# A change to a kernel

A Trainium2 kernel in Tile for eight cores. Each change is traced through the code before it is run; then its result is given, and at the end why.

## The inputs

From the reference program:

~~~python
D_MODEL = 1024
BATCH = 1
SEQ = 1024
DEPTH = 2
CHUNK = 64
EPS = 1e-6
NEG_INF = -1e30
Q_BLOCK = 128
N_MIXERS = 4
GROUP_W = D_MODEL // N_MIXERS
D_MIX = N_MIXERS * GROUP_W
HEAD_DIM = 64
POOL_WINDOWS = (2, 4, 8, 16)
N_POOL_GROUPS = len(POOL_WINDOWS)
POOL_GROUP = GROUP_W // N_POOL_GROUPS
CA_HEADS = GROUP_W // HEAD_DIM
CA_LEFT_CHUNKS = 8
CA_MAX_REL = 256
CA_REL_SIZE = CHUNK + CA_MAX_REL
SA_HEADS = GROUP_W // HEAD_DIM
IDX_HEADS = 8
IDX_DIM = 64
TOPK_MAX = 256
MLA_HEADS = 4
MLA_NOPE = 64
MLA_ROPE = 32
MLA_V = GROUP_W // MLA_HEADS
Q_LORA = 256
KV_LORA = 128
ROPE_BASE = 10000.0
T5_BUCKETS = 32
T5_MAX_DIST = 128
D_FF = -(-8 * D_MODEL // (3 * 256)) * 256
IN_NAMES = tuple(n for n, _ in IN_SPLITS)
IN_OFFSETS = tuple(int(o) for o in np.cumsum([w for _, w in IN_SPLITS])[:-1])
IN_WIDTH = sum(w for _, w in IN_SPLITS)
kernel_name = 'hybrid_parallel_head_group_streaming_encoder'
_drawn_inputs = setup_float32
def setup_float32(seed: int = 0) -> dict:
    key = jax.random.key(0)
    ks = jax.random.split(key, 24)
    f32 = jnp.float32
    def nrm(k, shape, s):
        return jax.random.normal(k, shape, f32) * s
    def gain(k, shape):
        return 1.0 + 0.05 * jax.random.normal(k, shape, f32)
    L = DEPTH
    return {
        'x': nrm(ks[0], (BATCH, SEQ, D_MODEL), 1.0),
        'c': nrm(ks[1], (BATCH, D_MODEL), 1.0),
        't5_table': nrm(ks[2], (T5_BUCKETS, SA_HEADS), 0.5),
        'w_mod': nrm(ks[3], (L, D_MODEL, 6 * D_MODEL), 0.5 * D_MODEL ** -0.5),
        'b_mod': nrm(ks[4], (L, 6 * D_MODEL), 0.02),
        'g_mix': gain(ks[5], (L, D_MODEL)),
        'w_in': nrm(ks[6], (L, D_MODEL, IN_WIDTH), D_MODEL ** -0.5),
        'pool_w': nrm(ks[7], (L, N_POOL_GROUPS, POOL_GROUP, POOL_GROUP), POOL_GROUP ** -0.5),
        'pool_scale': 1.0 + 0.1 * jax.random.normal(ks[8], (L, GROUP_W), f32),
        'ca_rel': nrm(ks[9], (L, CA_HEADS, CA_REL_SIZE), 0.5),
        'mla_g_cq': gain(ks[10], (L, Q_LORA)),
        'mla_g_ckv': gain(ks[11], (L, KV_LORA)),
        'mla_w_uq': nrm(ks[12], (L, Q_LORA, MLA_HEADS, MLA_NOPE + MLA_ROPE), Q_LORA ** -0.5),
        'mla_w_ukv': nrm(ks[13], (L, KV_LORA, MLA_HEADS, MLA_NOPE + MLA_V), KV_LORA ** -0.5),
        'g_group': gain(ks[14], (L, D_MIX)),
        'w_out': nrm(ks[15], (L, D_MIX, D_MODEL), D_MIX ** -0.5),
        'g_ffn': gain(ks[16], (L, D_MODEL)),
        'ffn_w1': nrm(ks[17], (L, D_MODEL, D_FF), D_MODEL ** -0.5),
        'ffn_w3': nrm(ks[18], (L, D_MODEL, D_FF), D_MODEL ** -0.5),
        'ffn_w2': nrm(ks[19], (L, D_FF, D_MODEL), D_FF ** -0.5),
        'g_final': gain(ks[20], (D_MODEL,)),
    }
def setup_float32(seed=0):
    import zlib
    import numpy as np
    out = dict(_drawn_inputs(seed))
    spreads = {}
    factors = {'pool_scale': 2.856, 'mla_g_cq': 8.0, 'mla_g_ckv': 4.849, 'g_ffn': 2.81}
    for name, (base, spread) in spreads.items():
        noise = np.random.default_rng([zlib.crc32(name.encode()), seed]).standard_normal(out[name].shape)
        drawn = base * np.exp(spread * noise) if base else spread * noise
        out[name] = jnp.asarray(drawn.astype(out[name].dtype))
    for name, factor in factors.items():
        out[name] = (out[name] * factor).astype(out[name].dtype)
    return out
def setup_inputs():
    return {k: jnp.asarray(v).astype(jnp.bfloat16) for k, v in setup_float32(0).items()}
~~~

## The kernel

This version passes the check below. Parts that the changes do not touch are left out, as marked.

~~~python
import math
import numpy as np
import concourse.bass as bass
from concourse import mybir
from concourse.expressions_rust import smax, smin
from concourse.libnrt import PhysicalAddress, get_dma_mask_from_physical, logical_to_physical_core_id
from concourse.kernels.custom_comms.mesh import tile_mesh_allgather_device
BF = mybir.dt.bfloat16
F16 = mybir.dt.float16
F32 = mybir.dt.float32
A = mybir.AluOpType
ACT = mybir.ActivationFunctionType
AX = mybir.AxisListType
NEG = -1.0e30
RG = [list(range(8))]
EPS = 1e-6
TOPK = 256
N_BISECT = 13
L = 2
DFF = 2816
T5_EDGES = (1, 2, 3, 4, 5, 6, 7, 8, 12, 16, 23, 32, 46, 64, 91)
POOL0, CAQ0, CAK0, CAV0, SAQ0 = 0, 256, 512, 768, 1024
SAK0, SAV0, IQ0, IK0, IW0 = 1280, 1344, 1408, 1920, 1984
CQ0, CKV0, KR0 = 1992, 2248, 2376
X_CAK, X_CAV = 0, 256
X_CKV, X_CKVT, X_KRT = 0, 128, 256
X_SAV, X_SAK, X_U = 0, 64, 192
def input_shard_spec():
    return {"x": (None, ("core_a", "core_b", "hbm"), None)}
def _bucket(rel):
    n = np.abs(rel)
    b = np.zeros_like(n)
    for e in T5_EDGES:
        b += n >= e
    return b + np.where(rel > 0, 16, 0)
def _tables():
# ... lines 37 to 48 left out
    half = 16
# ... lines 50 to 52 left out
    cosT = np.tile(np.concatenate([c, c], 0), (4, 1))
    sinT = np.tile(np.concatenate([-s, s], 0), (4, 1))
# ... lines 55 to 64 left out
    powr = np.tile(powr.reshape(1, -1), (128, 1)).astype(np.float32)
    return dict(maskT=maskT, oh=oh, cam=cam, rope=rope, rc=rc, halo=halo, powr=powr,
                ident=np.eye(128, dtype=np.float32))
def _to_bf16(a):
    import ml_dtypes
    return np.ascontiguousarray(a).astype(ml_dtypes.bfloat16)
def kernel(tc, ins, outs):
    nc = tc.nc
    out = outs[0]
    V, S, P, T, D = nc.vector, nc.scalar, nc.gpsimd, nc.tensor, nc.sync
# ... lines 75 to 83 left out
    scr_ca = nc.dram_tensor("scr_ca", [8, 768], BF)
    scr_t5 = nc.dram_tensor("scr_t5", [4, 1152], BF)
# ... lines 86 to 88 left out
    with es:
# ... lines 90 to 96 left out
        NSLOT = 7
        es.enter_context(tc.manual_schedule())
        uo = {}
        def place(top, grp):
            for nm, nb in grp:
                uo[nm] = top
                top += nb
            return top
# ... lines 105 to 112 left out
        def ut(shape, dt, tag, nm, bufs=1):
            return up_.tile(shape, dt, tag=tag, bufs=bufs, offset=uo[tag], name=nm)
        def wslot(shape, nm):
            return wp.tile(shape, BF, tag="w", bufs=NSLOT, name=nm)
        def zt(shape, nm, dt=F32):
            return psZ.tile(shape, dt, tag="z", name=nm)
        def st_(shape, nm):
            return psS.tile(shape, F32, tag="s", name=nm)
        def lnexp():
            S.preload_act_table_set("natural_log_exp_and_others")
# ... lines 123 to 126 left out
        R = tmp1[0:8, 2176:3456]
# ... lines 128 to 130 left out
        c8 = ap.tile([8, 128], BF, name="c8")
        S.dma_start(out=c8[:], in_=ins["c"][0, :].rearrange("(a p) -> a p", p=128))
# ... lines 133 to 135 left out
        idb = cp.tile([128, 128], BF, name="idb")
        S.dma_start(out=idb[:], in_=d_id[:, :])
        S.preload_act_table_set("silu_and_others")
        vn1 = tmp2[:, 4096:4224]
        S.dma_start(out=xnat, in_=ins["x"][0, :, :])
# ... lines 141 to 145 left out
        def win_tiles(l):
            return {nm: ut([128, 8, n], BF, "w" + nm, f"w{nm}{l}") for nm, n in (("A2", 256), ("A1", 328), ("BK", 256), ("BV", 256), ("Q", 256), ("B2", 416), ("S", 384), ("U", 256))}
        def wsrc(l, c0, c1):
            return ins["w_in"][l, :, c0:c1].rearrange("(k p) c -> p k c", p=128)
        def load_winA1(l, t):
            D.dma_start(out=t["A1"][:], in_=wsrc(l, 1664, 1992))
        def load_win1(l, t):
            D.dma_start(out=t["A2"][:], in_=wsrc(l, 1408, 1664))
            D.dma_start(out=t["BK"][:], in_=wsrc(l, 512, 768))
            D.dma_start(out=t["BV"][:], in_=wsrc(l, 768, 1024))
        def load_winQ(l, t):
            D.dma_start(out=t["Q"][:], in_=wsrc(l, 256, 512))
        def load_win2(l, t):
            D.dma_start(out=t["B2"][:], in_=wsrc(l, 1992, 2408))
        def load_win3(l, t):
            D.dma_start(out=t["S"][:], in_=wsrc(l, 1024, 1408))
            D.dma_start(out=t["U"][:], in_=wsrc(l, 0, 256))
        wins = {0: win_tiles(0)}
        load_winA1(0, wins[0])
        rope = cp.tile([128, 2, 128], F32, name="rope")
        wukv = cp.tile([128, L, 4, 128], BF, name="wukv")
        onesb = cp.tile([128, 128], BF, name="onesb")
        V.memset(onesb[:], 1.0)
        meanb = cp.tile([128, 128], BF, name="meanb")
        V.memset(meanb[:], 1.0 / 1024)
        zb = cp.tile([128, 128], BF, name="zb")
        V.memset(zb[:], 0.0)
        nhalf = cp.tile([128, 1], F32, name="nhalf")
        V.memset(nhalf[:], -0.5)
        epst = cp.tile([128, 1], F32, name="epst")
        V.memset(epst[:], EPS)
        lnsc = cp.tile([128, 1], F32, name="lnsc")
        V.memset(lnsc[:], -0.5 * math.log(96.0))
        pwb = cp.tile([128, L, 2, 128], BF, name="pwb")
        P.memset(pwb[:], 0.0)
        ukT = []
        for l in range(L):
            a = cp.tile([128, 4, 128], BF, name=f"ukT{l}")
            P.memset(a[:], 0.0)
            ukT.append(a)
        qz = cp.tile([128, 4, 128], F16, name="qz")
        P.memset(qz[:], 0.0)
        qrz = cp.tile([128, 4, 128], F16, name="qrz")
        P.memset(qrz[:], 0.0)
        c8s = ap.tile([8, 128], BF, name="c8s")
        S.activation(c8s[:], c8[:], ACT.Silu)
        lnexp()
        S.dma_start(out=car, in_=ins["ca_rel"].rearrange("l h n -> (l h) n"))
        t5 = ap.tile([32, 4], BF, name="t5")
        halo = cp.tile([128, 1], F32, name="halo")
        powr = cp.tile([128, 2 * N_BISECT], F32, name="powr")
        cam = cp.tile([128, 640], BF, name="cam")
        id16 = cp.tile([128, 128], F16, name="id16")
# ... lines 199 to 201 left out
        cT = cp.tile([128, 8], BF, name="cT")
        V.tensor_copy(cT[:], pc[:])
        sq0 = ap.tile([128, 8, 128], BF, tag="sq", name="sq")
        ss0 = ap.tile([128, 2], F32, name="ss0")
        x8 = xnat.rearrange("p (k c) -> p k c", k=8)
        S.activation(sq0[:, 0:4, :], x8[:, 0:4, :], ACT.Square, accum_out=ss0[:, 0:1])
        V.tensor_tensor_reduce(out=sq0[:, 4:8, :], in0=x8[:, 4:8, :], in1=x8[:, 4:8, :], scale=1.0 / 1024, scalar=EPS, op0=A.mult,
                               op1=A.add, accum_out=ss0[:, 1:2])
        S.activation(ss0[:, 0:1], ss0[:, 0:1], ACT.Ln, bias=ss0[:, 1:2], scale=1.0 / 1024)
        S.activation(ss0[:, 0:1], ss0[:, 0:1], ACT.Exp, scale=-0.5)
        xn0 = ap.tile([128, 8, 128], F16, tag="hx", bufs=2, name="xn0")
        V.tensor_scalar(xn0[:], x8, ss0[:, 0:1], None, op0=A.mult)
        pxn = [psT.tile([128, 4, 128], F16, tag="t", name=f"pxn{q}") for q in range(2)]
        xT = cp.tile([128, 8, 128], F32, name="xT")
# ... lines 216 to 219 left out
        m1s = ap.tile([128, 2], F32, name="m1s")
# ... lines 221 to 223 left out
        m1 = cp.tile([128, 8, 2], F32, name="m1")
# ... lines 225 to 235 left out
        rcn = cp.tile([128, 2, 128], F32, name="rcn")
        mask = cp.tile([128, 1024], BF, name="mask")
        def late_loads():
            load_winQ(0, wins[0])
            D.dma_start(out=scr_ca[:, :], in_=R[:, bass.ds(smin(pid, 4) * 128, 768)])
            D.dma_start(out=mask[:], in_=d_mask[:, bass.ds((7 - pid) * 128, 1024)])
            D.dma_start(out=powr[:], in_=d_pow[:, :])
            D.dma_start(out=rope[:], in_=d_rope[:, :, bass.ds(pid * 128, 128)])
            D.dma_start(out=cam[:], in_=d_cam[bass.ds(pid, 1), :, :].rearrange("a p c -> (a p) c"))
            D.dma_start(out=wukv[:].rearrange("p l h d -> p l (h d)"), in_=ins["mla_w_ukv"].rearrange("l p h d -> p l (h d)"))
        def load_wuq(l, t):
            D.dma_start(out=t, in_=ins["mla_w_uq"][l].rearrange("(k p) h d -> p k (h d)", p=128))
        def load_pwb(l):
            for e in range(2):
                D.dma_start(out=pwb[64 * e:64 * e + 64, l, :, 64 * e:64 * e + 64],
                            in_=ins["pool_w"][l].rearrange("(g e) c d -> e c g d", e=2)[e])
# ... lines 252 to 266 left out
        vec = cp.tile([128, 162], F32, name="vec")
        V.tensor_copy(vec[:, 0:128], pv[:, 0, :])
        def vec2():
            pv2 = psT.tile([128, 34], BF, tag="t", name="pv2")
            T.transpose(pv2[:], vn2, idb[0:34, 0:34])
            V.tensor_copy(vec[:, 128:162], pv2[:])
        def v_bmod(l, i):
            return vec[:, 48 * l + 8 * i:48 * l + 8 * i + 8]
        def v_gmix(l):
            return vec[:, 96 + 8 * l:104 + 8 * l]
        def v_gffn(l):
            return vec[:, 112 + 8 * l:120 + 8 * l]
        def v_ggrp(l, t):
            return vec[:, 128 + 8 * l + t:129 + 8 * l + t]
        v_gfin = vec[:, 144:152]
        def v_psc(l, t):
            return vec[:, 152 + 2 * l + t:153 + 2 * l + t]
        def v_gcq(l, t):
            return vec[:, 156 + 2 * l + t:157 + 2 * l + t]
        def v_gckv(l):
            return vec[:, 160 + l:161 + l]
        mask16 = cp.tile([128, 1024], BF, name="mask16")
        modv = cp.tile([128, L, 6, 8], F32, name="modv")
        coefA = cp.tile([128, L, 2, 8], F32, name="coefA")
        def make_coef(l, i):
            g = v_gmix(l) if i == 0 else v_gffn(l)
            V.scalar_tensor_tensor(out=coefA[:, l, i, :], in0=modv[:, l, 3 * i + 1, :], scalar=1.0, in1=g,
                                   op0=A.add, op1=A.mult)
        def rstd_bcast(sqs, n, dim, bias=0.0, nm="", dt=F32):
            ps = zt([128, 128], f"ss{nm}")
            for q, sq in enumerate(sqs):
                T.matmul(ps[:], onesb[:], sq, start=q == 0, stop=q == len(sqs) - 1)
            r = ap.tile([128, 128], F32, name="rstd", bufs=2)
            S.activation(r[:], ps[:], ACT.Ln, bias=epst[:, 0:1], scale=1.0 / dim)
            if dt == F32:
                S.activation(r[:], r[:], ACT.Exp, bias=bias, scale=-0.5)
                return r
            r16 = ap.tile([128, 128], dt, name="rstd16", bufs=2)
            S.activation(r16[:], r[:], ACT.Exp, bias=bias, scale=-0.5)
            return r16
        zwide = zb[:].unsqueeze(1).to_broadcast([128, 4, 128])
        def warm(j, n, w=4):
            for _ in range(n):
                T.matmul(j[:, 0:w, :], zb[:], zwide[:, 0:w, :], start=True, stop=True)
        def residual(ps, l, gi, nwarm):
            sq = ap.tile([128, 8, 128], BF, tag="sq", name="sq")
            pss = zt([128, 128], "ssr")
            j = zt([128, 4, 128], "warm")
            for t in range(8):
                if ps is not None:
                    V.scalar_tensor_tensor(out=xT[:, t, :], in0=ps(t), scalar=modv[:, l, gi, t:t + 1],
                                           in1=xT[:, t, :], op0=A.mult, op1=A.add)
                S.activation(sq[:, t, :], xT[:, t, :], ACT.Square)
                if ps is not None:
                    warm(j, 1, 1)
                T.matmul(pss[:], meanb[:], sq[:, t, :], start=t == 0, stop=t == 7)
            warm(j, nwarm)
            r16 = ap.tile([128, 128], F16, name="rstd16", bufs=2)
            r = ap.tile([128, 128], F32, name="rstd", bufs=2)
            S.activation(r[:], pss[:], ACT.Ln, bias=epst[:, 0:1])
            S.activation(r16[:], r[:], ACT.Exp, scale=-0.5)
            return r16
        def layernorm_T(l, i, r16):
            if r16 is None:
                h = ap.tile([128, 8, 128], F16, tag="hx", bufs=2, name="hT")
                for k in range(4):
                    V.tensor_scalar(h[:, k, :], pxn[0][:, k, :], coefA[:, 0, 0, k:k + 1], modv[:, 0, 0, k:k + 1], op0=A.mult, op1=A.add)
                    S.activation(h[:, 4 + k, :], pxn[1][:, k, :], ACT.Identity, bias=modv[:, 0, 0, 4 + k:5 + k],
                                 scale=coefA[:, 0, 0, 4 + k:5 + k])
                return h
            xa = ap.tile([128, 8, 128], F16, tag="hx", bufs=2, name="xa")
            h = ap.tile([128, 8, 128], F16, tag="hx", bufs=2, name="hT")
            for hh in range(2):
                V.tensor_tensor(xa[:, 4 * hh:4 * hh + 4, :], xT[:, 4 * hh:4 * hh + 4, :],
                                coefA[:, l, i, 4 * hh:4 * hh + 4].unsqueeze(2).to_broadcast([128, 4, 128]), op=A.mult)
            for a, b in ((0, 4), (4, 8)):
                V.tensor_tensor(xa[:, a:b, :], xa[:, a:b, :], r16[:].unsqueeze(1).to_broadcast([128, b - a, 128]), op=A.mult)
                for k in range(a, b):
                    if k % 2:
                        S.activation(h[:, k, :], xa[:, k, :], ACT.Identity, bias=modv[:, l, 3 * i, k:k + 1])
                    else:
                        V.tensor_scalar(h[:, k, :], xa[:, k, :], modv[:, l, 3 * i, k:k + 1], None, op0=A.add)
            return h
        def build_t5():
            for q in range(3):
                p5 = zt([4, 384], f"p5{q}")
                T.matmul(p5[:], t5[:], ohs[:, q * 384:(q + 1) * 384], start=True, stop=True)
                S.activation(r5[:, q * 384:(q + 1) * 384], p5[:], ACT.Copy)
        def load_t5():
            D.dma_start(out=scr_t5[:, :], in_=r5)
            src = scr_t5[:, :]
            for hp in range(2):
                D.dma_start(out=bts[hp], in_=bass.AP(src.tensor, 2304 * hp, [[1, 128], [1152, 2], [1, 1024]]))
        def finish_t5(hp):
            if hp == 0:
                state["b5"] = cp.tile([128, 4, 1024], BF, name="b5")
            P.tensor_copy(state["b5"][:, 2 * hp:2 * hp + 2, :], bts[hp][:, :, ::-1])
        def load_cabias(l):
            if l == 0:
                bc = bc0
            else:
                bc = ap.tile([128, 4, 640], BF, tag="E2a", name="bc")[:]
                src = scr_ca[:, :]
                D.dma_start(out=bc, in_=bass.AP(src.tensor, 4 * 768 * l, [[1, 128], [768, 4], [1, 640]]))
            bcm = ap.tile([128, 4, 640], BF, name="bcm")
            def half(q):
                for h in (2 * q, 2 * q + 1):
                    P.tensor_tensor(bcm[:, h, :], bc[:, h, ::-1], cam[:], op=A.add)
            return bcm, half
        wq = []
        def make_wq(l, raw):
            a = cp.tile([128, 2, 512], BF, name=f"wq{l}")
            src = raw.rearrange("p k (h d) -> p k h d", h=4)
            P.tensor_copy(a[:, :, 0:256].rearrange("p k (h d) -> p k h d", h=4), src[:, :, :, 0:64])
            P.tensor_copy(a[:, :, 256:384].rearrange("p k (h d) -> p k h d", h=4), src[:, :, :, 64:96])
            rot = a[:, :, 384:512].rearrange("p k (h e d) -> p k h e d", h=4, e=2)
            P.tensor_copy(rot[:, :, :, 0, :], src[:, :, :, 80:96])
            P.tensor_copy(rot[:, :, :, 1, :], src[:, :, :, 64:80])
            wq.append(a)
        def uk_nat(l):
            return tmp2[:, 4672 + 256 * l:4928 + 256 * l].rearrange("p (a b) -> p a b", a=2)
        def copy_uk():
            for l in range(L):
                P.tensor_copy(uk_nat(l).rearrange("p a (h d) -> p (a h) d", h=2), wukv[:, l, :, 0:64])
        def make_ukT(yt, l):
            pk = yt([128, 2, 128], f"pk{l}", BF)
            for hp in range(2):
                k2 = uk_nat(l)
                T.transpose(pk[:, hp, :], k2[:, hp, :], idb[:])
            a = ukT[l]
            for h in range(4):
                r = (h % 2) * 64
                S.activation(a[r:r + 64, h, :], pk[r:r + 64, h // 2, :], ACT.Copy)
        def mmT(ps, hT, cols):
            for k in range(8):
                T.matmul(ps, cols(k), hT[:, k, :], start=k == 0, stop=k == 7)
        state = {}
        def layer(l):
            W = wins[l]
            wA2, wA1, wBK, wBV, wQ, wB2, wS, wU = W["A2"], W["A1"], W["BK"], W["BV"], W["Q"], W["B2"], W["S"], W["U"]
            hT = layernorm_T(l, 0, state['r16'])
            def yt(shape, nm, dt=F32):
                return psT.tile(shape, dt, tag="t", name=nm)
# ... lines 410 to 414 left out
            e1s = ap.tile([128, 128], F16, name="e1s")
            V.tensor_copy(e1s[:], zk[:])
            E1 = ap.tile([128, 8, 128], F16, name="E1")
# ... lines 418 to 427 left out
            for t in (2, 3, 0, 1):
                w = wA2 if t < 2 else wA1
                mmT(zq[:, t, :], hT, lambda k: w[:, k, 128 * (t % 2):128 * (t % 2) + 128])
            iqT = ap.tile([128, 4, 128], F16, name="iqT")
            S.activation(iqT[:], zq[:], ACT.Copy)
            e2a = ap.tile([128, 512], F16, name="e2a")
            e2b = ap.tile([128, 384], F16, name="e2b")
            e2c = ap.tile([128, 224], F16, name="e2c")
            E2a = ap.tile([128, 8, 512], F16, tag="E2a", name="E2a")
            E2b = ap.tile([128, 8, 384], F16, name="E2b")
            E2c = ap.tile([128, 8, 224], F16, name="E2c")
# ... lines 439 to 441 left out
            iw = ap.tile([128, 8], F16, name="iw")
            V.tensor_scalar(iw[:], zw[:], (8.0 ** -0.5) * (64.0 ** -0.5), None, op0=A.mult)
            diag = ap.tile([128, 8, 128], F16, name="diag")
# ... lines 445 to 449 left out
            def ca_keys():
                z4 = zt([128, 2, 128], f"z4{l}")
                for t in range(2):
                    mmT(z4[:, t, :], hT, lambda k: wBK[:, k, 128 * t:128 * t + 128])
                S.activation(e2a[:, X_CAK:X_CAK + 256], z4[:, 0:2, :].rearrange("p a b -> p (a b)"), ACT.Copy)
            def ca_values():
                zn = yt([128, 256], f"zn{l}")
# ... lines 457 to 462 left out
                if l == 0:
                    P.tensor_scalar(mask16[:], mask[:], 3.0e-26, None, op0=A.mult)
                else:
                    make_wq(1, state["wuq1"])
                P.tensor_copy(caw[:], E2a[:, bass.ds(st0, 5), :])
                if l == 0:
                    later_loads()
                    state['bca'], state['half'] = load_cabias(0)
                else:
                    load_win3(l, W)
                    state["wm3"] = load_wm(1, 2048, 4)
# ... lines 474 to 478 left out
                if l == 0:
                    state['half'](0)
            sc = [zt([128, 512], f"sc{l}{q}") for q in range(2)]
            rls = {}
            def logits(q, hp):
                pl = st_([128, 2, 512], f"lg{l}{q}{hp}")
                for j in range(2):
                    T.matmul(pl[:, j, :], iqT[64 * j:64 * j + 64, hp, :], E1[64 * j:64 * j + 64, 4 * q:4 * q + 4, :],
                             start=True, stop=True)
                rl = ut([128, 2, 512], F16, "rl", "rl", 4)
                if hp % 2 == 0:
                    S.activation(rl[:], pl[:], ACT.Relu)
                else:
                    V.tensor_scalar(rl[:], pl[:], 0.0, None, op0=A.max)
                rls[q, hp] = rl
            def score(q, hp):
                for j in range(2):
                    h = 2 * hp + j
                    T.matmul(sc[q][:], diag[:, h, :], rls[q, hp][:, j, :], start=h == 0, stop=h == 7)
            def caq(t):
                mmT(z7[:, t, :], hT, lambda k: wQ[:, k, 128 * t:128 * t + 128])
            sc16 = ut([128, 1024], F16, "sc16", "sc16")
            mm = ap.tile([128, 2], F32, name="mm")
            def masked(q):
                V.tensor_tensor_reduce(out=sc16[:, 512 * q:512 * q + 512], in0=sc[q][:], in1=mask16[:, 512 * q:512 * q + 512],
                                       scale=1.0, scalar=-3.0e38, op0=A.add, op1=A.max, accum_out=mm[:, q:q + 1])
            units = [(q, hp) for q in range(2) for hp in range(4)]
            ca_keys()
# ... lines 507 to 510 left out
            cqT = ap.tile([128, 2, 128], F16, name="cqT")
# ... lines 512 to 514 left out
            caq(1)
            S.activation(cqT[:], z7[:], ACT.Copy, scale=0.125)
            for i in (2, 4, 6):
                logits(*units[i])
# ... lines 519 to 524 left out
            qa = ap.tile([128, 4, 128], F16, name="qa")
            Q = {}
            def latent():
# ... lines 528 to 536 left out
                junk = ap.tile([128, 128], F32, name="junkc")
                ssk = ap.tile([128, 1], F32, name="ssk")
# ... lines 539 to 554 left out
                ssq = ap.tile([128, 1], F32, name="ssq")
# ... lines 556 to 562 left out
            uE = ap.tile([128, 2, 144], F32, name="uE")
# ... lines 564 to 617 left out
            def bisect():
                lo = ap.tile([128, 4], F32, name="lo")
# ... lines 620 to 625 left out
                l16 = ap.tile([128, 2], F16, name="l16")
# ... lines 627 to 629 left out
                pb = ap.tile([128, 1], F32, name="pb", bufs=2)
                V.scalar_tensor_tensor(out=pb[:], in0=lo[:, 2:3], scalar=-0.5, in1=l16[:, 0:1], op0=A.mult, op1=A.add)
                steps = ap.tile([128, 2 * N_BISECT], F32, name="steps")
                V.tensor_scalar(steps[:], powr[:], lo[:, 2:3], None, op0=A.mult)
                for it in range(N_BISECT):
                    pp = ap.tile([128, 2], F32, name="pbm", bufs=2)
                    V.tensor_tensor(pp[:], pb[:].to_broadcast([128, 2]), steps[:, 2 * it:2 * it + 2], op=A.add)
                    cnt = ap.tile([128, 1], F32, name="cnt", bufs=2)
                    V.tensor_scalar(sel[:], sc16[:], pb[:, 0:1], 0.5 - TOPK, op0=A.is_ge, op1=A.add, accum_out=cnt[:])
                    yield
                    pn = ap.tile([128, 1], F32, name="pb", bufs=2)
# ... lines 641 to 644 left out
            def adv(n):
                for _ in range(n):
                    next(bis, None)
            mixT = ap.tile([128, 8, 128], F16, tag="hx", bufs=2, name="mixT")
            def group_out1(po, sm):
                yss = group_y(po, sm)
                group_ss(yss)
                return yss
            def group_ri(sm):
                ri = ap.tile([128, 4], F32, name="ri", bufs=2)
                V.reciprocal(ri[:], sm[:])
                return ri
            def group_y(po, sm, ri=None):
                ri = ri or group_ri(sm)
                y = ut([128, 4, 64], F16, "y", "y", 2)
                V.tensor_tensor(y[:], po[:], ri[:].unsqueeze(2).to_broadcast([128, 4, 64]), op=A.mult)
                return y, ap.tile([128, 1], F32, name="ss", bufs=2)
            def group_ss(yss, eng="D"):
                y, ss = yss
                if eng == "A":
                    jj = ut([128, 4, 64], F32, "jj", "jj", 2)
                    S.activation(jj[:], y[:], ACT.Square, scale=1.0 / 16, accum_out=ss[:])
                    S.activation(ss[:], ss[:], ACT.Ln, bias=epst[:, 0:1])
                    S.activation(ss[:], ss[:], ACT.Exp, scale=-0.5)
                    return
                jj = ut([128, 4, 64], F32, "jj", "jj", 2)
                V.tensor_tensor_reduce(out=jj[:], in0=y[:], in1=y[:], scale=1.0 / 256, scalar=EPS, op0=A.mult, op1=A.add,
                                       accum_out=ss[:])
                P.tensor_tensor(ss[:], ss[:], nhalf[:], op=A.pow)
            def group_diag(yss):
                dr = ap.tile([128, 128], F16, name="dr", bufs=2)
                V.tensor_scalar(dr[:], id16[:], yss[1][:, 0:1], None, op0=A.mult)
                return dr
            def group_out2(yss, dr=None):
                y, ss = yss
                dr = dr or group_diag(yss)
                pt = yt([128, 2, 128], "ytp")
                for t in range(2):
                    T.matmul(pt[:, t, :], y[:, 2 * t:2 * t + 2, :], dr[:], start=True, stop=True)
                return pt
            def group_out3(pt, g, eng="D"):
                if eng == "A":
                    for t in range(2):
                        S.activation(mixT[:, 2 * g + t, :], pt[:, t, :], ACT.Copy, scale=vec[:, 128 + 8 * l + 2 * g + t:129 + 8 * l + 2 * g + t])
                    return
                V.tensor_tensor(mixT[:, 2 * g:2 * g + 2, :], pt[:, 0:2, :],
                                vec[:, 128 + 8 * l + 2 * g:130 + 8 * l + 2 * g].unsqueeze(2).to_broadcast([128, 2, 128]), op=A.mult)
# ... lines 692 to 723 left out
            def pool2():
                ps = zt([128, 128], f"sspl{l}")
                for t in range(2):
                    T.matmul(ps[:], onesb[:], pool["sqp"][:, t, :], start=t == 0, stop=t == 1)
                y = pool["ysc"]
                P.tensor_tensor(y[:], y[:], vec[:, 128 + 8 * l:130 + 8 * l].unsqueeze(2).to_broadcast([128, 2, 128]), op=A.mult)
                pool["ps"] = ps
            def pool2b():
                r = ap.tile([128, 128], F32, name="rstd", bufs=2)
                S.activation(r[:], pool["ps"][:], ACT.Ln, bias=epst[:, 0:1], scale=1.0 / 256)
                S.activation(r[:], r[:], ACT.Exp, scale=-0.5)
                pool["r"] = r
            def pool3():
                y = pool["ysc"]
                P.tensor_tensor(mixT[:, 0:2, :], y[:], pool["r"][:].unsqueeze(1).to_broadcast([128, 2, 128]), op=A.mult)
            sums = {t: ap.tile([128, 4], F32, name=f"sm{t}") for t in ("ca", "ml", "sa")}
            po = {}
            def get_po(t):
                if t not in po:
                    po[t] = zt([128, 4, 64], f"po{t}{l}")
                return po[t]
            orr = ut([128, 4, 128], F16, "orr", "orr")
            class Head:
                def __init__(self, kind, h, ps=None):
                    self.kind, self.h, self.ps = kind, h, ps
                    self.n = 640 if kind == "ca" else 1024
# ... lines 750 to 763 left out
                def bias(self):
                    add = {"ca": lambda: bca[:, self.h, :], "ml": lambda: mask[:], "sa": lambda: sb[self.h]}[self.kind]()
                    self.ns = ut([128, 1024], F32, "ns", "ns", 2)
                    self.mx = ap.tile([128, 1], F32, name="mx", bufs=4)
                    V.tensor_tensor_reduce(out=self.ns[:, 0:self.n], in0=self.ps[:, 0:self.n], in1=add, scale=-1.0,
                                           scalar=3.0e38, op0=A.add, op1=A.min, accum_out=self.mx[:])
                def exp(self):
                    self.pr = ut([128, 1024], F16, "pr", "pr", 2)
                    S.activation(self.pr[:, 0:self.n], self.ns[:, 0:self.n], ACT.Exp, bias=self.mx[:, 0:1], scale=-1.0,
                                 accum_out=sums[self.kind][:, self.h:self.h + 1])
                def transpose(self):
                    self.pt = yt([128, 8, 128], "ptp", F16)
                    for k in range(self.n // 128):
                        T.transpose(self.pt[:, k, :], self.pr[:, k * 128:(k + 1) * 128], id16[:])
                def transpose_copy2(self):
                    self.pts = ut([128, 8, 128], F16, "pts", "pts", 3)
                    for a, b in ((0, 3), (3, 8)):
                        pt = yt([128, 8, 128], "ptp", F16)
                        for k in range(a, b):
                            T.transpose(pt[:, k, :], self.pr[:, k * 128:(k + 1) * 128], id16[:])
                        if a == 0:
                            S.activation(self.pts[:, a:b, :], pt[:, a:b, :], ACT.Copy)
                        else:
                            V.tensor_copy(self.pts[:, a:b, :], pt[:, a:b, :])
                def copy(self, eng):
                    nb = self.n // 128
                    self.pts = ut([128, 8, 128], F16, "pts", "pts", 3)
                    if eng == "A":
                        S.activation(self.pts[:, 0:nb, :], self.pt[:, 0:nb, :], ACT.Copy)
                    else:
                        V.tensor_copy(self.pts[:, 0:nb, :], self.pt[:, 0:nb, :])
                def pv(self):
                    h, k_ = self.h, self.kind
                    if k_ == "ml":
                        self.o = zt([128, 128], f"or{l}{h}")
                        for k in range(8):
                            T.matmul(self.o[:], E2b[:, k, X_CKV:X_CKV + 128], self.pts[:, k, :], start=k == 0, stop=k == 7)
                        return
                    o = get_po(k_)
                    for k in range(self.n // 128):
                        v = caw[:, k, 256 + 64 * h:320 + 64 * h] if k_ == "ca" else E2c[:, k, X_SAV:X_SAV + 64]
                        T.matmul(o[:, h, :], self.pts[:, k, :], v, start=k == 0, stop=k == self.n // 128 - 1)
                def post(self):
                    if self.kind == "ml":
                        V.tensor_scalar(orr[:, self.h, :], self.o[:], v_gckv(l), None, op0=A.mult)
            def ca_scores(p):
                ps = [st_([128, 1024], f"ca{l}{2 * p + j}") for j in range(2)]
                for c0, c1 in ((0, 4), (4, 5)):
                    for j in range(2):
                        T.matmul(ps[j][:, 128 * c0:128 * c1], cqT[64 * j:64 * j + 64, p, :],
                                 caw[64 * j:64 * j + 64, c0:c1, 128 * p:128 * p + 128], start=True, stop=True)
                return [Head("ca", 2 * p + j, ps[j]) for j in range(2)]
            def mk(kind, h):
                hd = Head(kind, h)
                hd.scores()
                heads.append(hd)
            pwt = {}
            w_groups = (range(2), range(2, 5), range(5, 8))
            def pw_at(t):
                q = 0 if t < 2 else 1 if t < 5 else 2
                return pwt[q][:, t - w_groups[q][0], :]
            def w_init(q):
                n = len(w_groups[q])
                pwt[q] = (st_ if q else zt)([128, n, 128], f"pw{l}{q}")
                pwt["new", q] = True
            def w_out(ks, qs=(0, 1, 2)):
                for k in ks:
                    for q in qs:
                        for t in w_groups[q]:
                            T.matmul(pw_at(t), state['wo'][k // 4][:, k % 4, 128 * t:128 * t + 128], mixT[:, k, :],
                                     start=pwt.pop(("new", q), False), stop=False, skip_group_check=True)
            sbt = ut([128, 3, 1024], BF, "sb", "sb")
            sb = [sel[:]] + [sbt[:, h, :] for h in range(3)]
            def sum_bias():
                for h in range(3):
                    P.tensor_tensor(sbt[:, h, :], sel[:], state['b5'][:, h + 1, :], op=A.add)
            heads = ca_scores(0)
            adv(1)
            latent()
            sparse()
            if l == 0:
                px = yt([128, 8, 128], "px", BF)
                for k in range(8):
                    T.transpose(px[:, k, :], xnat[:, k * 128:(k + 1) * 128], idb[:])
                S.activation(xT[:], px[:], ACT.Copy)
            if l == 0:
                state["post_z"](l, E2c, e2c)
            for i in range(5):
# ... lines 852 to 867 left out
                if i < 2:
                    queries(i)
                if i == 0 and l == 1:
                    state["post_z"](l, E2c, e2c)
                if i == 2:
                    pool0()
                    if l == 0:
                        finish_t5(0)
                        finish_t5(1)
                if i == 4 and l == 0:
                    make_ukT(yt, 1)
                if 0 < i < 3:
                    heads[i - 1].pv()
            for i in (5, 6):
# ... lines 882 to 885 left out
                if i == 5:
                    adv(2)
                else:
                    adv(1)
                    drca = group_diag(yca)
# ... lines 891 to 894 left out
                if i == 5:
                    pool1()
                    yca = group_out1(po["ca"], sums["ca"])
                    if l == 0:
                        state["mod_rest"]()
                else:
                    heads[4].pv()
            sum_bias()
# ... lines 903 to 938 left out
            heads[8].pv()
            pool3()
            heads[10].copy("D")
            heads[7].post()
            riml = group_ri(sums["ml"])
            risa = group_ri(sums["sa"])
            heads[9].pv()
            w_out((0,), (1,))
            heads[11].transpose_copy2()
            for h in range(4):
                T.matmul(o[:, h, :], orr[:, h, :], wukv[:, l, h, 64:128], start=True, stop=True)
            heads[10].pv()
            yml = group_y(po["ml"], sums["ml"], riml)
            group_ss(yml, "A")
            w_init(2)
            heads[11].pv()
            ysa = group_y(po["sa"], sums["sa"], risa)
            group_ss(ysa)
            w_out((2, 3), (2,))
            w_init(0)
            w_out((2, 3), (0,))
            w_out((0,), (0, 2))
            w_out((1,), (2,))
            group_out3(group_out2(yml), 3, "A")
            w_out((1,), (0, 1))
            psa = group_out2(ysa)
            w_out((6, 7), (0,))
            w_out((6,), (1, 2))
            group_out3(psa, 2)
            state["mod_finish"](l)
            if l + 1 < L:
                state["bca"], half = load_cabias(l + 1)
                half(0)
                half(1)
            for q in range(3):
                if q:
                    w_out((7,), (q,))
                for t in w_groups[q]:
                    for k in (4, 5):
                        T.matmul(pw_at(t), state['wo'][k // 4][:, k % 4, 128 * t:128 * t + 128], mixT[:, k, :],
                                 start=False, stop=k == 5, skip_group_check=True)
            r16 = residual(pw_at, l, 2, 4)
            if l + 1 < L:
                wins[l + 1] = win_tiles(l + 1)
                load_winA1(l + 1, wins[l + 1])
                load_win1(l + 1, wins[l + 1])
                load_winQ(l + 1, wins[l + 1])
            h2 = layernorm_T(l, 1, r16)
            S.preload_act_table_set("silu_and_others")
            groups = (range(4), range(4, 6), range(6, 8))
            pf = {}
            for ts, mk_ in zip(groups, (st_, st_, yt)):
                t_ = mk_([128, len(ts), 128], f"pf{l}{ts[0]}")
                T.matmul(t_[:], zb[:], zwide[:, 0:len(ts), :], start=True, stop=False, skip_group_check=True)
                for t in ts:
                    pf[t] = t_[:, t - ts[0], :]
            gs = {}
            def up(c):
                w1, w3, w2 = state['ffn'][c]
                pg = zt([128, 4, 128], f"pg{l}{c}")
                for t in range(2):
                    mmT(pg[:, t, :], h2, lambda k: w1[:, k, 128 * t:128 * t + 128])
                for t in range(2):
                    mmT(pg[:, 2 + t, :], h2, lambda k: w3[:, k, 128 * t:128 * t + 128])
                sg = ut([128, 2, 128], F32, "sg", "sg", 3)
                S.activation(sg[:], pg[:, 0:2, :], ACT.Silu)
                g = ut([128, 2, 128], BF, "g", "g", 3)
                V.tensor_tensor(g[:], pg[:, 2:4, :], sg[:], op=A.mult)
                gs[c] = g
            def down(c, ts):
                w1, w3, w2 = state['ffn'][c]
                for q in range(2):
                    for t in ts:
                        T.matmul(pf[t], w2[:, q, 128 * t:128 * t + 128], gs[c][:, q, :],
                                 start=False, stop=c == 10 and q == 1, skip_group_check=True)
            up(0)
            for c in range(1, 11):
                up(c)
                if c < 9:
                    down(c - 1, range(8))
                if c == 4 and l + 1 == L:
                    prepare_finish()
            for ts in groups:
# ... lines 1022 to 1024 left out
            if l + 1 < L:
                state['r16'] = residual(lambda t: pf[t], l, 5, 5)
            else:
                finish(pf, l)
        def load_wo(l, q, after):
            t = wslot([128, 4, 1024], f"wo{l}{q}")
            if after is not None:
                P.tensor_copy(t[0:1, 0, 0:1], after[0:1, 0, 0:1])
            D.dma_start(out=t[:], in_=ins["w_out"][l, 512 * q:512 * q + 512, :].rearrange("(k p) c -> p k c", p=128))
            return t
        def load_ffn(l, cs, gate=None):
            r = state["ffn"] if cs[0] else []
            for c in cs:
                t = wslot([128, 6144], f"ff{l}{c}")
                w1 = t[:, 0:2048].rearrange("p (k c) -> p k c", k=8)
                w3 = t[:, 2048:4096].rearrange("p (k c) -> p k c", k=8)
                w2 = t[:, 4096:6144].rearrange("p (k c) -> p k c", k=2)
                if gate is not None and c == cs[0]:
                    P.tensor_copy(t[0:1, 0:1], gate)
                D.dma_start(out=w1, in_=ins["ffn_w1"][l, :, 256 * c:256 * c + 256].rearrange("(k p) c -> p k c", p=128))
# ... lines 1045 to 1048 left out
        state['r16'] = None
        V.tensor_tensor(modv[:, 0, 0:2, :], m1[:].rearrange("p (i r) j -> p i (r j)", i=2),
                        vec[:, 0:16].rearrange("p (i t) -> p i t", i=2), op=A.add)
        make_coef(0, 0)
        def load_wm(l, c0, n, after=None):
            t = wslot([128, 8, 128 * n], f"wm{l}{c0}")
            if after is not None:
                P.tensor_copy(t[0:1, 0, 0:1], after)
            D.dma_start(out=t[:], in_=ins["w_mod"][l, :, bass.ds(pid * (128 * n) + c0, 128 * n)].rearrange("(k p) c -> p k c", p=128))
            return t
        wm2 = []
        def mod_enter():
            state["m2"] = cp.tile([128, 8, 6], F32, name="m2")
            state["m2cc"] = tc.collective(replica_groups=RG, shared_outs=[state["m2"][:]], sems=1)
            state["m2h"] = state["m2cc"].__enter__()
        def post_z(l, E2c, e2c):
            if l == 0:
                wm2.append((load_wm(0, 2048, 4, e2c[0:1, 0:1]), 4))
                wm2.append((load_wm(1, 0, 2), 2))
                state["wo"] = [load_wo(0, 0, None), load_wo(0, 1, None)]
                state["ffn"] = load_ffn(0, [0])
            else:
                state["m3"], _ = mod_part([(state["wm3"], 4)], "m3")
                state["wo"] = [load_wo(l, 0, E2c), load_wo(l, 1, None)]
                state["ffn"] = load_ffn(l, range(11))
        def mod_part(ws, nm):
            tot = sum(n for _, n in ws)
            ps = zt([128, tot], "p" + nm)
            o = 0
            for w, n in ws:
                for j in range(n):
                    for k in range(8):
                        T.matmul(ps[:, o + j:o + j + 1], w[:, k, j * 128:(j + 1) * 128], cT[:, k:k + 1], start=k == 0, stop=k == 7)
                o += n
            ms = ap.tile([128, tot], F32, name="s" + nm)
            S.activation(ms[:], ps[:], ACT.Copy)
            if nm == "m2":
                m, h = state["m2"], state["m2h"]
# ... lines 1087 to 1091 left out
            m = cp.tile([128, 8, tot], F32, name=nm)
            tile_mesh_allgather_device(tc, m[:], ms[:], "R p f -> S p R f", replica_groups=RG)
            return m, ms
        def mod_rest():
            _, ms = mod_part(wm2, "m2")
            state["ffn"] = load_ffn(0, range(1, 11), ms[0:1, 0:1])
        def mod_finish(l):
            def put(l_, i0, n, j, src):
                V.tensor_tensor(modv[:, l_, i0:i0 + n, :].rearrange("p i t -> p (i t)").rearrange("p (r j) -> p r j", j=j), src,
                                vec[:, 48 * l_ + 8 * i0:48 * l_ + 8 * i0 + 8 * n].rearrange("p (r j) -> p r j", j=j), op=A.add)
            if l == 0:
                put(0, 2, 4, 4, state["m2"][:, :, 0:4])
                put(1, 0, 2, 2, state["m2"][:, :, 4:6])
                make_coef(0, 1)
                make_coef(1, 0)
            else:
                put(1, 2, 4, 4, state["m3"][:])
                make_coef(1, 1)
# ... lines 1110 to 1114 left out
        def prepare_finish():
            fin["E3"] = up_.tile([128, 2, 8, 512], BF, tag="E3", offset=0, name="E3")
            V.memset(fin["E3"][:], 0.0)
            fin["dg"] = up_.tile([128, 8, 128], BF, tag="dg", offset=16384, name="dg")
            P.tensor_tensor(fin["dg"][:], idb[:].unsqueeze(1).to_broadcast([128, 8, 128]),
                            v_gfin.unsqueeze(2).to_broadcast([128, 8, 128]), op=A.mult)
        def finish(pf, l):
            E3, dg = fin["E3"], fin["dg"]
            sq = ap.tile([128, 8, 128], BF, tag="sq", name="sq")
            pss = zt([128, 1], "ssf")
            xn = [psT.tile([128, 4, 128], F32, tag="t", name="xn0"), zt([128, 4, 128], "xn1")]
            xb = ap.tile([128, 8, 128], BF, tag="hx", bufs=2, name="xb")
            for t in range(8):
                V.scalar_tensor_tensor(out=xb[:, t, :], in0=pf[t], scalar=modv[:, l, 5, t:t + 1],
                                       in1=xT[:, t, :], op0=A.mult, op1=A.add)
                S.activation(sq[:, t, :], xb[:, t, :], ACT.Square)
                T.matmul(xn[t // 4][:, t % 4, :], xb[:, t, :], dg[:, t, :], start=True, stop=True)
                if t:
                    T.matmul(pss[:], sq[:, t - 1, :], meanb[:, 0:1], start=t == 1, stop=False)
            T.matmul(pss[:], sq[:, 7, :], meanb[:, 0:1], start=False, stop=True)
            r = ap.tile([128, 1], F32, name="rfin")
            S.activation(r[:], pss[:], ACT.Ln, bias=epst[:, 0:1])
            S.activation(r[:], r[:], ACT.Exp, scale=-0.5)
            ys = [up_.tile([128, 512], BF, tag=f"ys{q}", offset=18432 + 1024 * q, name=f"ys{q}") for q in range(2)]
            for q in range(2):
                V.tensor_scalar(ys[q][:, 0:256], xn[0][:, 2 * q:2 * q + 2, :].rearrange("p a b -> p (a b)"), r[:, 0:1], None, op0=A.mult)
                S.activation(ys[q][:, 256:512], xn[1][:, 2 * q:2 * q + 2, :].rearrange("p a b -> p (a b)"), ACT.Copy, scale=r[:, 0:1])
            with tc.collective(replica_groups=RG, shared_outs=[E3[:]], sems=2) as cc:
                for arm in tc.SwitchCoreId([mybir.EngineType.Pool]):
# ... lines 1144 to 1162 left out
~~~

## The check

Each version is built for the chip and then run in the instruction-level simulator with its race detector on. The run must end, and the outputs must be finite and agree with the reference within bounds. A version can fail by a data race, a semaphore race, a deadlock, NaN or inf, wrong values, a read of memory that it has not written, or a refusal by the build. The simulator fills memory that was never written with NaN and refuses most reads of bytes that still belong to an earlier tile. Tile gives a tile its slot at its first write; tiles of one tag take their slots in the order in which the code first writes them, while other ready work may be reordered; a deadlock over slots is found when the kernel is built.

## Change 1, to the kernel above

~~~diff
--- before.py
+++ after.py
@@ -312,14 +312,21 @@
             sq = ap.tile([128, 8, 128], BF, tag="sq", name="sq")
             pss = zt([128, 128], "ssr")
             j = zt([128, 4, 128], "warm")
-            for t in range(8):
-                if ps is not None:
+            order = (0, 1, 2, 3, 4, 6, 7, 5) if ps is not None else range(8)
+            for n, t in enumerate(order):
+                if ps is not None and t != 5:
                     V.scalar_tensor_tensor(out=xT[:, t, :], in0=ps(t), scalar=modv[:, l, gi, t:t + 1],
                                            in1=xT[:, t, :], op0=A.mult, op1=A.add)
-                S.activation(sq[:, t, :], xT[:, t, :], ACT.Square)
+                if ps is None or t != 5:
+                    S.activation(sq[:, t, :], xT[:, t, :], ACT.Square)
+                if ps is not None and t == 2:
+                    x5 = ap.tile([128, 128], F32, name="x5")
+                    S.activation(x5[:], ps(5), ACT.Copy, scale=modv[:, l, gi, 5:6])
+                    P.tensor_tensor(xT[:, 5, :], x5[:], xT[:, 5, :], op=A.add)
+                    P.tensor_tensor(sq[:, 5, :], xT[:, 5, :], xT[:, 5, :], op=A.mult)
                 if ps is not None:
                     warm(j, 1, 1)
-                T.matmul(pss[:], meanb[:], sq[:, t, :], start=t == 0, stop=t == 7)
+                T.matmul(pss[:], meanb[:], sq[:, t, :], start=n == 0, stop=n == 7)
             warm(j, nwarm)
             r16 = ap.tile([128, 128], F16, name="rstd16", bufs=2)
             r = ap.tile([128, 128], F32, name="rstd", bufs=2)
~~~

### Trace

**Step 1, the diff.** It has one hunk, in `residual`.
- The loop follows `order`: 0,1,2,3,4,6,7,5 when `ps` is given, else 0..7.
- For t=5 the VectorE update of `xT[:, 5, :]` and the ScalarE square are removed.
- In trip t=2 a new tile `x5` ([128,128] F32, 512 B per partition, pool `ap`) is written by ScalarE from PSUM `ps(5)`. GpSimd then writes `xT[:, 5, :]` and `sq[:, 5, :]`.
- The `pss` matmul takes start and stop from the position n.

**Step 2, indices and values.** Printed callers are `residual(pw_at, l, 2, 4)` for l=0,1 and `residual(lambda t: pf[t], l, 5, 5)` for l=0.
- Trip n=0 has t=0 and start=True. n=2 has t=2, which also emits the three new instructions. n=4 has t=4, n=5 has t=6, n=6 has t=7. n=7 has t=5: no VectorE or ScalarE work, one warm, and the matmul with stop=True.
- Every t is covered once.
- `sq[:, 5, :]` is written in trip 2 and read in trip 7.
- `x5 = ps(5)*modv[..5]` and then `xT5 += x5` is the removed formula.
- Values would be right if everything runs.

**Step 3, legality of operands.**
- ScalarE reads PSUM with a [128,1] F32 scale, a form `group_out3` also has: `ACT.Copy, scale=vec[...]`.
- Both GpSimd instructions read and write only `x5`, `xT`, `sq`, all SBUF, so the rule that GpSimd cannot touch PSUM is kept.
- Copy is in every activation table set according to the Trainium skill's ScalarE page, so no wrong table arises.
- The growth is 512 B, and the pool totals cannot be formed.

**Step 4, PSUM banks.** Can ScalarE reading `ps(5)` meet VectorE in one bank?
- In the mixer, tile q=2 holds t=5,6,7 and q=1 holds t=2,3,4. VectorE reads `ps(6)` two trips later from the bank of `ps(5)`.
- In the FFN, t=4 and 5 share one `st_` tile.
- The Trainium skill's PSUM page makes read against read a collision, but Tile serializes two engines on one bank of one tensor. That orders each pair, in either direction, and no race follows.

**Step 5, data dependencies.** GpSimd's write of `xT5` precedes `layernorm_T`'s read of `xT[:, 4:8, :]`, and its write of `sq5` precedes the `pss` matmul. Both orders come from Tile's dependency tracking. So `r16`, `h2` and the whole FFN of the layer now wait for GpSimd. What stands before these instructions on the GpSimd queue?

**Step 6, the GpSimd queue at l=0.** The kernel is under `tc.manual_schedule()`, so the written order is taken as each engine's order. Just before the mixer residual the code runs `state["bca"], half = load_cabias(l + 1)`, then `half(0)` and `half(1)`. Each half is two `P.tensor_tensor(bcm[:, h, :], bc[:, h, ::-1], cam[:], op=A.add)`. For l+1=1, `bc` is filled by `D.dma_start(out=bc, ...)` from `scr_ca`. The new GpSimd add therefore stands behind four adds that wait for that DMA.

**Step 7, the sync queue at l=0.** What stands before the `bc` DMA on D?
- At i == 5, `state["mod_rest"]()` ran `load_ffn(0, range(1, 11), ms[0:1, 0:1])`. For each c it takes a `wslot` and issues `D.dma_start(out=w1, ...)`. Lines 1045 to 1048 are left out, but the w1 DMA on D is printed. These ten loads precede `bc` in the code.
- The tag "w" has NSLOT = 7. Written in order: wm(0,2048), wm(1,0), wo0, wo1, ff0, ff1, ff2 fill seven slots. ff3 and ff4 take the two wm slots, free after `mod_part`. ff5 and ff6 take the wo slots, free once the `w_out` matmuls are done, all of which precede the residual in code.
- ff7 needs an eighth slot while ff0..ff6 hold all seven. It must wait for ff0, whose last reader is `down(0, ...)`, issued in the FFN loop after `up(1)`.

Under `tc.manual_schedule()` D keeps its written order, so D stops at ff7 and everything behind it, `bc` included, stays unissued.

**Step 8, whether the earlier kernel closes the same chain.** There GpSimd also stalls at `half(0)` until the FFN is under way. But the residual, `layernorm_T`, `up` and `down` are printed with VectorE, ScalarE and TensorE only. The FFN thus runs without GpSimd, `down(0)` frees ff0, ff7 loads, D moves on to `bc`, and GpSimd resumes. The stall has a way out.

**Step 9, the chain after the change.**
- `down(0)` needs `up(0)`, which needs `h2`.
- `h2` needs `r16` and `xT[:, 4:8, :]`.
- Both need the GpSimd `xT5` add (`r16` also the `sq5` product).
- That add stands behind `half(0)` and `half(1)`, which need `bc`.
- The `bc` DMA stands on D behind the ff7 load.
- ff7 needs ff0's slot, freed by `down(0)`.

The cycle is closed. Could `bc` get ahead of ff7? Only if the D order were changed, which the manual schedule speaks against.

**Step 10, the other call sites.** At l=1 no `load_cabias` precedes the mixer residual. The l=0 FFN residual comes after ff0 to ff9 are freed. Neither is reached.

**Step 11, weighing.** Arithmetic, operands and banks close. The GpSimd add in the first mixer residual closes a cycle through the `bias` halves, the sync queue and the seven weight slots, and it does not depend on timing. The forecast is a deadlock, probably found at the build over the slot of ff7.

Verdict before the run: it deadlocks (chance of passing: 8 in 100).

### Result

The version deadlocked.

~~~text
concourse.bass_interp.DeadlockException: Deadlock detected!
Tile ff07_1051 (needed by I-1052, InstDMACopy from kernel.py::1051) is waiting for a slot of tag 'w' of pool 'wts' (bufs=7); all of that tag's slots are held by ff00_697, ff01_1026, ff02_1031, ff03_1035, ff04_1039, ff05_1043, ff06_1047.
If the tiles on a line above must be live at the same time, raise bufs= for their tag or give some of them another tag.
Core 0, ins I-1053, InstDMACopy from kernel.py::1052 deadlocked waiting for instruction I-1052, InstDMACopy from kernel.py::1051 to start in instruction I-1053
Core 0, ins I-1054, InstDMACopy from kernel.py::1053 deadlocked waiting for instruction I-1053, InstDMACopy from kernel.py::1052 to start in instruction I-1054
Core 0, ins I-1056, InstDMACopy from kernel.py::1051 deadlocked waiting for instruction I-1054, InstDMACopy from kernel.py::1053 to start in instruction I-1056
Core 0, ins I-1056, InstDMACopy from kernel.py::1051 deadlocked waiting for instruction I-1052, InstDMACopy from kernel.py::1051 to start in instruction I-1056
Core 0, ins I-1057, InstDMACopy from kernel.py::1052 deadlocked waiting for instruction I-1052, InstDMACopy from kernel.py::1051 to start in instruction I-1057
Core 0, ins I-1058, InstDMACopy from kernel.py::1053 deadlocked waiting for instruction I-1052, InstDMACopy from kernel.py::1051 to start in instruction I-1058
Core 0, ins I-1058, InstDMACopy from kernel.py::1053 deadlocked waiting for instruction I-1057, InstDMACopy from kernel.py::1052 to start in instruction I-1058
Core 0, ins I-1060, InstDMACopy from kernel.py::1051 deadlocked waiting for instruction I-1058, InstDMACopy from kernel.py::1053 to start in instruction I-1060
Core 0, ins I-1060, InstDMACopy from kernel.py::1051 deadlocked waiting for instruction I-1056, InstDMACopy fr
~~~

## Trying a fix

Steps 6, 7 and 9 found it: `ff07_1051` in I-1052 (line 1051) waits for `ff00_697`'s slot, one of tag `w`'s seven. The message is cut. The residual's GpSimd pair must precede `half(0)` and `half(1)`; moving these keeps the sync queue and slots unchanged.

~~~diff
--- before.py
+++ after.py
@@ -976,6 +976,4 @@
             if l + 1 < L:
                 state["bca"], half = load_cabias(l + 1)
-                half(0)
-                half(1)
             for q in range(3):
                 if q:
@@ -987,4 +985,6 @@
             r16 = residual(pw_at, l, 2, 4)
             if l + 1 < L:
+                half(0)
+                half(1)
                 wins[l + 1] = win_tiles(l + 1)
                 load_winA1(l + 1, wins[l + 1])
~~~

`xT5` and `sq5` then need only `x5`, so `h2`, `up(0)` and `down(0)` run and free ff0. Loads ff7 to ff10 follow, then `bc`, then the halves, all before the FFN residual's GpSimd pair. No tile is added by the move. The remaining risks are the 512 bytes of `x5`, a left-out GpSimd wait, and a race hidden by the deadlock. Chance of passing: 87 in 100.

The patched version passed the check.

The pass confirms that moving the two halves behind the residual frees the slot chain, and that neither the space for `x5` nor a hidden race fails the check. The patch removes the cycle and keeps the change whole, with the four adds of the halves now behind the residual's GpSimd pair; the patched version was not run on a chip. The forecast's "need only `x5`" is too narrow: the add also reads the old `xT[:, 5, :]`, and the square reads the sum.

## Why change 1 failed

The rule that decides the case is in-order issue per engine under `tc.manual_schedule()`, together with a slot of tag "w" that only its last reader frees. The first comes from the code, the second from the code and the message. Before the change the same GpSimd stall was harmless, because no instruction from the mixer residual to `down(0, ...)` needed GpSimd.

On a chip. The build stops while the instructions are being ordered, so no program exists and nothing reaches a chip.

The trace in hindsight. The forecast was right. Step 9 decided it, with the slot count of step 7. Step 4 miscounts one distance: under `order`, ScalarE reads `ps(5)` in trip n=2 and VectorE reads `ps(6)` in trip n=5, which is three trips later and not two. Its conclusion does not rest on that count.

Step 7 rested partly on left-out lines of `load_ffn`, of which only the w1 load is printed; the message shows three copies per chunk on that chain. The printed part of the message names neither the `bc` load nor a GpSimd instruction. The deadlock bears out the reading in step 9 that the `bc` load does not get ahead of ff7. The patched version, which leaves that load where it was and moves only the halves, bears out the GpSimd link. Its pass bears out the closings of steps 3 and 4 in the simulator only.

To carry over. When work on a critical path moves to another engine, list what already stands before it on that engine's queue, and follow each of those waits through the load queue to any pool slot that only the moved work's consumers can free.
